# A change to a kernel

A Trainium2 kernel in Tile. Each change is traced through the code before it is run; then its result is given, and at the end why.

## The inputs

From the reference program:

~~~python
D_MODEL = 1024
BATCH = 1
SEQ = 1024
DEPTH = 1
SSD_HEADS = 16
SSD_HEAD_DIM = 64
SSD_INNER = SSD_HEADS * SSD_HEAD_DIM
SSD_GROUPS = 2
SSD_STATE = 128
SSD_BC = SSD_GROUPS * SSD_STATE
SSD_CONV = 4
SSD_CONV_DIM = SSD_INNER + 2 * SSD_BC
SSD_CHUNK = 128
DT_MIN = 0.001
DT_MAX = 0.1
ATT_HEADS = 16
ATT_KV_HEADS = 4
ATT_HEAD_DIM = 64
ATT_INNER = ATT_HEADS * ATT_HEAD_DIM
IDX_HEADS = 8
IDX_DIM = 64
TOPK_MAX = 256
Q_BLOCK = 128
MIX_WIDTH = SSD_INNER + ATT_INNER
IN_SPLITS = (SSD_INNER, SSD_CONV_DIM, SSD_HEADS,
             ATT_INNER, ATT_KV_HEADS * ATT_HEAD_DIM, ATT_KV_HEADS * ATT_HEAD_DIM,
             IDX_HEADS * IDX_DIM, IDX_DIM, IDX_HEADS)
D_IN_PROJ = sum(IN_SPLITS)
D_FF = 2816
FFN_CONV = 3
LN_EPS = 1e-5
RMS_EPS = 1e-5
DEEPNORM_ALPHA = (2 * DEPTH) ** 0.25
DEEPNORM_BETA = (8 * DEPTH) ** -0.25
kernel_name = "hymba_ssd_dsa_convffn_deepnorm"
_first_inputs = setup_inputs
_narrow_inputs = setup_inputs
~~~

The reference program's inputs, by name, type and shape:

~~~text
x: float32 [1, 1024, 1024]
w_in: float32 [1, 1024, 4696]
ssd_conv_w: float32 [1, 4, 1536]
ssd_conv_b: float32 [1, 1536]
dt_bias: float32 [1, 16]
a_log: float32 [1, 16]
d_skip: float32 [1, 16]
ssd_norm_g: float32 [1, 1024]
idx_k_norm_g: float32 [1, 64]
idx_k_norm_b: float32 [1, 64]
w_out: float32 [1, 2048, 1024]
ln1_g: float32 [1, 1024]
ln1_b: float32 [1, 1024]
ffn_w_up: float32 [1, 1024, 5632]
ffn_conv_w: float32 [1, 3, 5632]
ffn_conv_b: float32 [1, 5632]
ffn_w_down: float32 [1, 2816, 1024]
ln2_g: float32 [1, 1024]
ln2_b: float32 [1, 1024]
~~~

## The kernel

This version passes the check below. Parts that the changes do not touch are left out, as marked.

~~~python
from contextlib import ExitStack
import concourse.bass as bass
import concourse.tile as tile
from concourse import mybir
from concourse._compat import with_exitstack
from concourse.masks import make_identity
F32 = mybir.dt.float32
F32R = mybir.dt.float32r
BF16 = mybir.dt.bfloat16
I32 = mybir.dt.int32
AF = mybir.ActivationFunctionType
OP = mybir.AluOpType
P = 128
L = 1024
D = 1024
NB = L // P
NK = D // P
PROJ = 4696
Z0, XBC0, DT0, Q0, K0, V0, QI0, KI0 = 0, 1024, 2560, 2576, 3600, 3856, 4112, 4624
DFF = 2816
NF = DFF // P
TOPK = 256
ALPHA = 2.0 ** 0.25
EPS = 1e-5
FILL = -3.0e38
BIG = 2.0 ** 100
ATT_SCALE = 0.125
ATT_PRIO = 500
ATT_STEP = 5.5
SSD_PRIO = 100
KDEL = 11
PRE = 2
TK = 2
MN = 5
EV_PRIO = 300
PAIRS = ((0, 7), (1, 6), (2, 5), (3, 4))
QA = 2
WB = 2
LNP = 6
TAILS = (3, 4)
WAT = 2
WAS = 1
TPT = ('tp', 'tp', 'ip')
QP = 2
CHAINS = (((7, "act"), (6, "dve")), ((5, "act"), (2, "act"), (4, "dve"), (3, "dve")))
def key_chunks(w):
    if w <= 512:
        return [(0, w)]
    return [(0, w // 2), (w // 2, w // 2)]
@with_exitstack
def hybrid_layer(ctx, tc, x, w_in, ssd_conv_w, ssd_conv_b, dt_bias, a_log, d_skip, ssd_norm_g,
# ... lines 52 to 59 left out
    consts = ctx.enter_context(tc.tile_pool(name="consts", bufs=1))
    pool = ctx.enter_context(tc.tile_pool(name="pool", bufs=1))
    psum = ctx.enter_context(tc.tile_pool(name="psum", bufs=1, space=bass.MemoryType.PSUM))
    dram = ctx.enter_context(tc.tile_pool(name="dram", bufs=1, space=bass.MemoryType.DRAM))
    BUFS = {"wr": 3, "wh": 3, "wl": 3, "t4": 18, "wo": 8, "pp": 8, "pt": 3, "tx": 4}
    S2, EV = 5, 2
    PBUFS = {"ip": 2, "lg": 3, "tp": 2, "pv": 1}
    def big(name, dtype=F32, shape=(P, 1024), tag="t4"):
        return pool.tile(list(shape), dtype, name=name, tag=tag, bufs=BUFS[tag])
    def bank(name, tag, shape=(P, 512)):
        return psum.tile(list(shape), F32, name=name, tag=tag, bufs=PBUFS[tag])
    def small(name, shape, dtype=F32, bufs=2):
        return pool.tile(list(shape), dtype, name=name, tag=name, bufs=bufs)
    def mid(name, dtype=F32, shape=(P, 512), tag="s2"):
        return pool.tile(list(shape), dtype, name=name, tag=tag, bufs=S2 if tag == "s2" else EV)
    def f(t):
        return t.bitcast(F32)
    def bcast_row(src, n, offset=0):
        return bass.AP(tensor=src.tensor, offset=src.offset + offset, ap=[[0, P], [1, n]])
# ... lines 79 to 82 left out
    ident = consts.tile([P, P], F32, name="ident")
# ... lines 84 to 86 left out
    tri = consts.tile([P, P], F32, name="tri")
    nc.gpsimd.affine_select(tri, ones, pattern=[[1, P]], compare_op=OP.is_ge, fill=0.0, base=0,
                            channel_multiplier=-1)
    cmask = consts.tile([P, 2 * P], BF16, name="cmask")
# ... lines 91 to 93 left out
    eps_t = consts.tile([P, 1], F32, name="eps")
    nc.vector.memset(eps_t, EPS)
    q_dr = dram.tile([D, L], F32, name="q_dr")
    k_dr = dram.tile([256, L], F32, name="k_dr")
    y_dr = dram.tile([2 * D, L], F32, name="y_dr")
    r_dr = dram.tile([L, D], F32, name="r_dr")
    h_dr = dram.tile([L, D], F32, name="h_dr")
    v_dr = dram.tile([L, 256], F32, name="v_dr")
    z_dr = dram.tile([L, D], F32, name="z_dr")
    a_dr = dram.tile([P, P], F32, name="a_dr")
    g_dr = dram.tile([DFF // 2, 3, 512], F32, name="g_dr")
    gs_dr = dram.tile([DFF // 2, 2, 4, 512], F32, name="gs_dr")
    def split(raw, hi, lo, on_pool=False, lo_on_dve=False):
        if on_pool:
            nc.gpsimd.tensor_scalar(hi, raw, 1.0, 1.0, op0=OP.mult, op1=OP.mult)
        else:
            nc.scalar.activation(hi, raw, AF.Copy)
        (nc.vector if lo_on_dve else nc.gpsimd).tensor_tensor(lo, raw, f(hi), op=OP.subtract)
    def w_cols(src, c0, n, width, on_pool=False):
        raw = big("w_raw", tag="wr", shape=(P, NK, P))
        pieces = c0 if isinstance(c0, list) else [(c0, n)]
        at = 0
        for col, m in pieces:
            nc.sync.dma_start(raw[:, :, at:at + m], bass.AP(
                tensor=src.tensor, offset=src.offset + col, ap=[[width, P], [P * width, NK], [1, m]]))
            at += m
        hi = big("w_hi", F32R, tag="wh", shape=(P, NK, P))
        lo = big("w_lo", F32R, tag="wl", shape=(P, NK, P))
        split(raw[:, :, :at], hi[:, :, :at], lo[:, :, :at], on_pool)
        return hi, lo, at
    def w_rows(src, k0, nk, c0, n, width, tags=("wh", "wl"), on_pool=False, lo_on_dve=False):
        raw = big("w_raw", tag="wr", shape=(P, nk, n))
        nc.sync.dma_start(raw, bass.AP(tensor=src.tensor, offset=src.offset + k0 * P * width + c0,
                                       ap=[[width, P], [P * width, nk], [1, n]]))
        hi = big("w_hi", F32R, tag=tags[0], shape=(P, nk, n))
        lo = big("w_lo", F32R, tag=tags[1], shape=(P, nk, n))
        split(raw, hi, lo, on_pool, lo_on_dve)
        return hi, lo
    def three(ps, ah, al, bh, bl, start, stop, onto=False):
        nc.tensor.matmul(ps, ah, bh, start=start, stop=False, skip_group_check=onto)
        nc.tensor.matmul(ps, ah, bl, start=False, stop=False, skip_group_check=onto)
        nc.tensor.matmul(ps, al, bh, start=False, stop=stop, skip_group_check=onto)
    def cols_half(w, mov, half, tag="ip"):
        hi, lo, m = w
        ps = bank("proj", tag)
        for k in range(NK):
            three(ps[:m], hi[:, k, :m], lo[:, k, :m], mov[0](half, k), mov[1](half, k), k == 0, k == NK - 1)
        return ps
# ... lines 142 to 147 left out
    dtb = consts.tile([P, 16], F32, name="dtb")
    nc.sync.dma_start(dtb, bcast_row(dt_bias, 16))
    alg = consts.tile([P, 16], F32, name="alg")
    nc.sync.dma_start(alg, bcast_row(a_log, 16))
    dsk = consts.tile([P, 16], F32, name="dsk")
# ... lines 153 to 172 left out
        ps = cols_half(w_small, xt, half)
# ... lines 174 to 176 left out
        ps = bank("sgp", "tp")
# ... lines 178 to 181 left out
    def layer_norm_stats(src, n, mv):
        st = small("bnst", (P, 2, 6))
        nst = (n + 511) // 512
        for j in range(nst):
            nc.vector.bn_stats(st[:, j, :], src[:, j * 512:min(n, j * 512 + 512)])
        nc.vector.bn_aggr(mv, st[:, :nst, :])
    wq = consts.tile([P, NB, 8], F32, name="wq")
    nc.vector.tensor_scalar(wq, tok[:, :, 80:88], 8.0 ** -0.5, None, op0=OP.mult)
    mv8 = consts.tile([P, NB, 2], F32, name="mv8")
    rs8 = consts.tile([P, NB], F32, name="rs8")
# ... lines 192 to 205 left out
        ps = bank("kip", "tp")
# ... lines 207 to 232 left out
        ps = bank("acsps", "tp")
# ... lines 234 to 249 left out
    PACK = [(7,), (6,), (5,), (4, 2), (3,)]
# ... lines 251 to 275 left out
    def topk_gen():
        thr, val, cand = [], [], []
        for e, ch in enumerate(CHAINS):
            thr.append(consts.tile([P, len(ch)], F32, name=f"thr{e}"))
            val.append(consts.tile([P, len(ch)], F32, name=f"val{e}"))
# ... lines 281 to 286 left out
        top, at, tile16 = {}, 2048, None
# ... lines 288 to 326 left out
        m3 = consts.tile([P, 512], BF16, name="mask3")
# ... lines 328 to 330 left out
        zero = consts.tile([P, 1], F32, name="zero1")
# ... lines 332 to 366 left out
    STAGES = ([("k", 0), ("k", 1), ("q", 0), ("q", 1), ("q", 2), ("c", 8), ("c", 10)],
# ... lines 368 to 379 left out
    def load_ahead(n):
        while stream and len(ready) < n:
            sp = stream.pop(0)
            ready.append(w_cols(w_in, sp[1], P, PROJ, on_pool=True) if sp[0] == "c" else
                         w_rows(w_in, sp[2], 4, sp[1], 256, PROJ, on_pool=True))
    def next_w(ahead=1):
        load_ahead(1)
        w = ready.pop(0)
        load_ahead(ahead)
        return w
# ... lines 390 to 402 left out
    cw = consts.tile([P, 68], F32, name="cw")
    ps = bank("cwps", "tp")
    nc.tensor.transpose(ps[:, :68], crow[:68], ident[:68, :68])
    nc.scalar.activation(cw, ps[:, :68], AF.Copy)
    def qk_tile(dst, t, halves=(0, 1), w=None):
        w = w or next_w()
        for half in halves:
            ps = cols_half(w, xt, half)
            o = mid("qkout", tag="ev")
            with tc.high_priority(EV_PRIO):
                nc.scalar.activation(o, ps, AF.Copy)
            nc.scalar.dma_start(dst[t * P:(t + 1) * P, half * 512:half * 512 + 512], o)
            yield
    bc = {}
    xs = [[], []]
    def conv_tile(j):
# ... lines 419 to 434 left out
        else:
# ... lines 436 to 439 left out
            for c4 in range(2):
                ps = bank("xsp", "tp")
                for c in range(4):
                    nc.tensor.transpose(ps[:, c * P:(c + 1) * P], t[:, (c4 * 4 + c) * P:(c4 * 4 + c + 1) * P], ident)
                for c in range(2):
                    nc.scalar.activation(xs[g][c4 * 2 + c][:, :, jj * P:(jj + 1) * P],
                                         ps[:, c * 256:c * 256 + 256].rearrange("p (c n) -> p c n", c=2), AF.Copy)
    def heads(ap, g, c):
        return ap[:, c, g * 8:g * 8 + 8][:, :, None].to_broadcast([P, 8, 64])
    def hv(t):
        return t.rearrange("p (h n) -> p h n", h=8)
    def ssd_gen(g, tag):
        dt, acs, eacs, cd, dd = decays
        bt, ct = bc[8 + g], bc[10 + g]
        state = None
        for c in range(NB):
            cs = slice(c * P, (c + 1) * P)
            if c % 4 == 0:
                ps = bank("btp", "tp")
                for j in range(4):
                    nc.tensor.transpose(ps[:, j * P:(j + 1) * P], bt[:, (c + j) * P:(c + j + 1) * P], ident)
                btok = mid("btok", shape=(P, 4, P))
                nc.scalar.activation(btok, ps.rearrange("p (j n) -> p j n", j=4), AF.Copy)
            ab = big("acsb", tag=tag, shape=(P, 8, P))
            nc.sync.dma_start(ab, bass.AP(tensor=a_dr.tensor, offset=a_dr.offset + (c * 16 + g * 8) * P,
# ... lines 465 to 469 left out
            nc.scalar.activation(lm, lm, AF.Exp, scale=-1.0)
            ps = bank("cbps", "tp")
            nc.tensor.matmul(ps[:, :P], bt[:, cs], ct[:, cs], start=True, stop=True)
            cb = small("cbm", (P, P))
            nc.vector.tensor_tensor(cb, ps[:, :P], tri, op=OP.mult)
            nc.vector.tensor_tensor(lm, lm, cb[:, None, :].to_broadcast([P, 8, P]), op=OP.mult)
            xc = xs[g][c // 2][:, c % 2, :]
            xd = [mid("xdt"), mid("xdd") if c < NB - 1 else None]
            nc.gpsimd.tensor_tensor(hv(xd[0]), hv(xc), heads(dt, g, c), op=OP.mult)
            if c < NB - 1:
                nc.gpsimd.tensor_tensor(hv(xd[1]), hv(xc), heads(dd, g, c), op=OP.mult)
            skip = mid("skip")
            nc.gpsimd.tensor_tensor(hv(skip), hv(xc), dsk[:, g * 8:g * 8 + 8][:, :, None].to_broadcast([P, 8, 64]),
                                    op=OP.mult)
            yield
            if c:
                po = bank("yoff", "lg")
                nc.tensor.matmul(po, ct[:, cs], state, start=True, stop=True)
                off = mid("off")
                nc.vector.tensor_tensor(hv(off), hv(po), heads(eacs, g, c), op=OP.mult)
                nc.gpsimd.tensor_tensor(skip, skip, off, op=OP.add)
            if c < NB - 1:
                pst = bank("stps", "lg")
                nc.tensor.matmul(pst, btok[:, c % 4, :], xd[1], start=True, stop=True)
                new = mid("state")
                if c:
                    nc.gpsimd.tensor_tensor(hv(new), hv(state), heads(cd, g, c), op=OP.mult)
# ... lines 497 to 499 left out
                state = new
            py = bank("yps", "lg")
            for h in range(8):
                nc.tensor.matmul(py[:, h * 64:h * 64 + 64], lm[:, h, :], xd[0][:, h * 64:h * 64 + 64],
                                 start=True, stop=True)
            nc.vector.tensor_tensor(xc, py, skip, op=OP.add)
            yield
    def gate_gen(g):
        ssq = small("ssq", (P, NB))
        for b in range(NB):
            bs = slice(b * P, (b + 1) * P)
            zs = mid("zs")
            nc.sync.dma_start(zs, z_dr[bs, g * 512:g * 512 + 512])
            nc.scalar.activation(zs, zs, AF.Silu)
            y = xs[g][b // 2][:, b % 2, :]
            (nc.vector if g else nc.gpsimd).tensor_tensor(y, y, zs, op=OP.mult)
            sq = mid("sq")
            nc.scalar.activation(sq, y, AF.Square, accum_out=ssq[:, b:b + 1])
            if b % 2:
                yield
        rst = small("rst", (P, NB))
        nc.scalar.activation(rst, ssq, AF.Sqrt, bias=eps_t, scale=1.0 / 512)
        nc.vector.reciprocal(rst, rst)
        for b in range(NB):
            y = xs[g][b // 2][:, b % 2, :]
            nc.vector.tensor_scalar(y, y, rst[:, b:b + 1], None, op0=OP.mult)
        for j in range(4):
            for half in range(2):
                ps = bank("yT", "tp")
                for b in range(4):
                    bb = half * 4 + b
                    nc.tensor.transpose(ps[:, b * P:(b + 1) * P], xs[g][bb // 2][:, bb % 2, j * P:(j + 1) * P], ident)
                o = mid("qkout", tag="ev")
                nc.scalar.activation(o, ps, AF.Copy, scale=cw[:, 60 + g * 4 + j:61 + g * 4 + j])
                nc.scalar.dma_start(y_dr[(g * 4 + j) * P:(g * 4 + j + 1) * P, half * 512:half * 512 + 512], o)
            yield
    v2 = [None] * 4
    def tok_proj_gen(c0, act, dst, d0):
        w = [next_w(1), next_w(0)]
        yield
        for b in range(NB):
            if b == 4:
                load_ahead(1)
            bs, ts = slice(b * P, (b + 1) * P), slice(b % 4 * P, b % 4 * P + P)
            ps = bank("tps", "ip")
            for k in range(NK):
                wh, wl = w[k // 4]
                three(ps[:, :256], xt[0](b // 4, k)[:, ts], xt[1](b // 4, k)[:, ts], wh[:, k % 4, :], wl[:, k % 4, :], k == 0, k == NK - 1)
            o = small("tout", (P, 256))
            with tc.high_priority(EV_PRIO):
                nc.scalar.activation(o, ps[:, :256], act)
            nc.scalar.dma_start(dst[bs, d0:d0 + 256], o)
            if b % 2 == 1:
                yield
    def v_load():
        for i in range(2):
            raw = big("vraw", tag="wr", shape=(P, 4, 256))
            nc.sync.dma_start(raw, bass.AP(tensor=v_dr.tensor, offset=v_dr.offset + 4 * i * P * 256,
                                           ap=[[256, P], [P * 256, 4], [1, 256]]))
            for j in range(4):
                if j % 2 == 0:
                    v2[i * 2 + j // 2] = big("v2", F32R, (P, 2, 4, P))
                t = v2[i * 2 + j // 2][:, j % 2]
                src = raw[:, j].rearrange("p (g n) -> p g n", g=4)
                nc.scalar.activation(t[:, :, :64], src, AF.Copy)
                nc.vector.tensor_tensor(t[:, :, 64:], src, f(t[:, :, :64]), op=OP.subtract)
    kk_ = []
    def k_load():
        for g in range(4):
            kr = big("kraw", tag="wr")
            for s in range(2):
                nc.sync.dma_start(kr[s * 64:s * 64 + 64], k_dr[g * 64:(g + 1) * 64, :])
            kh, kl = big("kh", F32R, tag="wo"), big("kl", F32R, tag="wo")
            nc.scalar.activation(kh, kr, AF.Copy, scale=-ATT_SCALE)
            nc.vector.scalar_tensor_tensor(kl, kr, -ATT_SCALE, f(kh), op0=OP.mult, op1=OP.subtract)
            kk_.append((kh, kl))
            yield
    q_ap = {}
    def q_load(b, j):
        qr = big("qraw", tag="wr", shape=(P, 8, P))
        for s in range(2):
            nc.sync.dma_start(qr[s * 64:s * 64 + 64], bass.AP(
                tensor=q_dr.tensor, offset=q_dr.offset + j * 512 * L + b * P, ap=[[L, 64], [64 * L, 8], [1, P]]))
        t = big("qst", F32R, shape=(P, 8, P))
        nc.scalar.activation(t, qr, AF.Copy)
        nc.gpsimd.tensor_tensor(t[64:], qr[64:], f(t[64:]), op=OP.subtract)
        for h in range(8):
            q_ap[b, j * 8 + h] = t[:, h, :]
    def att_unit(b, g):
# ... lines 589 to 593 left out
        for h in range(4):
            if w > 512:
                t = big("prob", tag="pp")
            elif h % 2 == 0:
                pair = big("prob", tag="pp", shape=(P, 2, 512))
                t = pair[:, 0]
            else:
                t = pair[:, 1]
            ck = key_chunks(w)
            for i, (c0, cn) in enumerate(ck):
                ps = bank("lgps", "lg")
                cw_ = max(cn, 256)
                nc.tensor.matmul(ps[:, :cw_], q_ap[b, g * 4 + h], kh[:, c0:c0 + cw_], start=True, stop=False)
                nc.tensor.matmul(ps[:, :cw_], q_ap[b, g * 4 + h], kl[:, c0:c0 + cw_], start=False, stop=True)
                last = i == len(ck) - 1
                nc.vector.tensor_tensor_reduce(t[:, c0:c0 + cn], ps[:, :cn], mask_ap[b][:, c0:c0 + cn], 1.0,
                                               -FILL if i == 0 else mx[:, 4 + h:5 + h], OP.add, OP.min,
                                               mx[:, h:h + 1] if last else mx[:, 4 + h:5 + h])
            nc.scalar.activation(t[:, :w], t[:, :w], AF.Exp, bias=mx[:, h:h + 1], scale=-1.0,
                                 accum_out=sm[:, h:h + 1])
            nc.vector.reciprocal(sm[:, 4 + h:5 + h], sm[:, h:h + 1])
            nc.gpsimd.tensor_scalar(t[:, :w], t[:, :w], sm[:, 4 + h:5 + h], 1.0, op0=OP.mult, op1=OP.mult)
            pr.append(t)
        pv = bank("pv", "pv")
        for kt in range(b + 1):
            ps = bank("ptp", TPT[kt % len(TPT)])
            for h in range(4):
                nc.tensor.transpose(ps[:, h * P:(h + 1) * P], pr[h][:, kt * P:(kt + 1) * P], ident)
            pt = big("pt", F32R, (P, 2, 512), tag="pt")
            nc.scalar.activation(pt[:, 0], ps, AF.Copy)
            nc.vector.tensor_tensor(pt[:, 1], ps, f(pt[:, 0]), op=OP.subtract)
            vv = v2[kt // 2][:, kt % 2, g, :]
            nc.tensor.matmul(pv, vv, pt[:, 0], start=kt == 0, stop=False)
            nc.tensor.matmul(pv, vv, pt[:, 1], start=False, stop=kt == b)
        o1 = mid("o1", tag="ev")[:64]
        nc.scalar.activation(o1, pv[64:], AF.Copy)
        ya = small("tout", (P, 2, P))
        pvv = pv.rearrange("p (a s n) -> p a s n", a=2, s=2)
        ov = o1.rearrange("p (a s n) -> p a s n", a=2, s=2)
        for s in range(2):
            nc.vector.tensor_tensor(ya[s * 64:s * 64 + 64], pvv[:64, :, s, :], ov[:, :, s, :], op=OP.add)
        c0 = D + g * 256
        nc.scalar.dma_start(bass.AP(tensor=y_dr.tensor, offset=y_dr.offset + c0 * L + b * P,
                                    ap=[[L, P], [P * L, 2], [1, P]]), ya)
    def y_load(row0, blocks):
        raw = big("y_raw", tag="wr", shape=(P, 4, 2, P))
        for i, b in enumerate(blocks):
            nc.sync.dma_start(raw[:, :, i, :], bass.AP(tensor=y_dr.tensor, offset=y_dr.offset + row0 * P * L + b * P,
                                                       ap=[[L, P], [P * L, 4], [1, P]]))
        hi = big("y_hi", F32R, tag="wh", shape=(P, 4, 2, P))
        lo = big("y_lo", F32R, tag="wl", shape=(P, 4, 2, P))
        split(raw, hi, lo)
        return hi, lo
    def out_gen(part, src, scale, order):
        def load(i):
            return w_rows(w_out, part * 4 + i, 1, 0, 1024, D, tags=("wh", "wl") if i < 1 else ("t4", "t4"),
                          lo_on_dve=part == 0 or i % 2 == 1)
        w = [load(i) for i in range(WB)]
        y = y_load(part * 4, order[0:2])
        w += [load(i) for i in range(WB, 4)]
        yield
        for n, b in enumerate(order):
            bs = slice(b * P, (b + 1) * P)
            if n and n % 2 == 0:
                y = y_load(part * 4, order[n:n + 2])
            for half in range(2):
                s = slice(half * 512, half * 512 + 512)
                xr = mid("xres")
                nc.sync.dma_start(xr, src[bs, s])
                ps = bank("ops", "ip")
                for k in range(4):
                    wh, wl = w[k]
                    three(ps, y[0][:, k, n % 2], y[1][:, k, n % 2], wh[:, 0, s], wl[:, 0, s], k == 0, k == 3)
                r = mid("rout")
                nc.vector.scalar_tensor_tensor(r, xr, scale, ps, op0=OP.mult, op1=OP.add)
                nc.scalar.dma_start(r_dr[bs, s], r)
            yield
    def ln_consts(g_src, b_src):
        gt, bt = big("ln_g"), big("ln_b")
        nc.sync.dma_start(gt, bcast_row(g_src, D))
        nc.sync.dma_start(bt, bcast_row(b_src, D))
        return gt, bt
    def layer_norm(r, gt, bt, on_pool, store):
        mv = small("lnmv", (P, 4))
        layer_norm_stats(r, D, mv[:, 0:2])
        nc.scalar.activation(mv[:, 2:3], mv[:, 1:2], AF.Sqrt, bias=eps_t, scale=1.0)
        nc.vector.reciprocal(mv[:, 2:3], mv[:, 2:3])
        if on_pool:
# ... lines 682 to 684 left out
            nc.vector.tensor_tensor(r, r, bt, op=OP.add)
            store(slice(0, D))
        else:
            for ns in (slice(0, 512), slice(512, 1024)):
                nc.vector.scalar_tensor_tensor(r[:, ns], r[:, ns], mv[:, 0:1], gt[:, ns], op0=OP.subtract, op1=OP.mult)
                nc.vector.scalar_tensor_tensor(r[:, ns], r[:, ns], mv[:, 2:3], bt[:, ns], op0=OP.mult, op1=OP.add)
                store(ns)
    def weave(*gens):
        live = [[g, n] for g, n in gens]
        while live:
            for item in list(live):
                for _ in range(item[1]):
                    try:
                        next(item[0])
                    except StopIteration:
                        live.remove(item)
                        break
    def steps(gen, n):
        for _ in range(n):
            try:
                next(gen)
            except StopIteration:
                return
    def chain(*gens):
        for g in gens:
            yield from g
    decays = decay_gen()
    def plan_gen(plan):
        for kind, i in plan:
            if kind == "c":
                yield from conv_tile(i)
            elif kind == "q" and QP and i >= 8 - QP:
                if i == 7:
                    ws = [next_w(1 if j < QP - 1 else 0) for j in range(QP)]
# ... lines 719 to 725 left out
            elif kind == "v":
                yield from tok_proj_gen(V0, AF.Copy, v_dr, 0)
            else:
                yield from tok_proj_gen(Z0 + i * 256, AF.Copy, z_dr, i * 256)
    def par(*gens):
        live = list(gens)
        while live:
            for g, n in list(live):
                try:
                    for _ in range(n):
                        yield next(g)
                except StopIteration:
                    live.remove((g, n))
    def idle(n):
        for _ in range(n):
            yield
    def prio(gen, off):
        while True:
            with tc.high_priority(off):
                try:
                    next(gen)
                except StopIteration:
                    return
            yield
    main = chain(plan_gen(STAGES[1]), par((plan_gen(STAGES[2]), 1), (prio(ssd_gen(0, "pp"), SSD_PRIO), 1)),
                 par((plan_gen(STAGES[3]), 1), (gate_gen(0), 1)),
                 par((plan_gen(STAGES[4]), 1), (chain(idle(KDEL), k_load()), 1), (chain(prio(ssd_gen(1, "pp"), SSD_PRIO), prio(gate_gen(1), SSD_PRIO)), 1)))
    weave((prio(score_gen(), 0), 1), (plan_gen(STAGES[0]), 1))
    weave((prio(topk_gen(), 0), TK), (main, MN))
    c_order = [(b, 2 * i + 2) for i, pair in enumerate(PAIRS) for b in pair]
    side = [(out_gen(p, src, sc, [b for b, n in o]), [o[0][1]] + [n for b, n in o]) for p, src, sc, o in
            ((0, x, ALPHA, [(b, 0) for b in range(NB)]), (1, r_dr, 1.0, [(b, 0) for b in range(NB)]), (2, r_dr, 1.0, c_order))]
    side = [(g, n) for g, need in side for n in need]
    def side_step(n, blocks):
        for _ in range(n):
            if not side or side[0][1] > blocks:
                return
            next(side.pop(0)[0])
    side_step(1, 0)
    q_load(PAIRS[0][0], 0)
    q_load(PAIRS[0][1], 0)
    v_load()
    q_load(PAIRS[0][0], 1)
    q_load(PAIRS[0][1], 1)
    side_step(PRE, 0)
    w_att = {}
    def att_w(g):
        w_att[g] = w_rows(w_out, 12 + g, 1, 0, 1024, D, tags=("wo", "wo"))
    done = 0
    for i, pair in enumerate(PAIRS):
        for g in range(4):
            for b in pair:
                with tc.high_priority(ATT_PRIO):
                    att_unit(b, g)
                done += b + 1
                while done >= ATT_STEP:
                    done -= ATT_STEP
                    side_step(1, 2 * i if g else 2 * i - 2)
            if i + 1 < len(PAIRS):
                if g == QA:
                    q_load(PAIRS[i + 1][0], 0)
                    q_load(PAIRS[i + 1][1], 0)
                if g == 3:
                    q_load(PAIRS[i + 1][0], 1)
                    q_load(PAIRS[i + 1][1], 1)
            elif g >= WAT:
                att_w(g - WAT)
    for g in range(4):
        if g not in w_att:
            side_step(WAS, NB)
            att_w(g)
    side_step(100, NB)
    fw = consts.tile([P, 192], F32, name="fw")
    frow = [mid(f"frow{i}", shape=(P, P)) for i in range(2)]
    wsrc = lambda r0, n: bass.AP(tensor=ffn_conv_w.tensor, offset=ffn_conv_w.offset + r0 * P, ap=[[P, n], [1, P]])
    nc.sync.dma_start(frow[0], wsrc(0, P))
    nc.sync.dma_start(frow[1][0:4], wsrc(P, 4))
    nc.sync.dma_start(frow[1][4:48], bass.AP(tensor=ffn_conv_b.tensor, offset=ffn_conv_b.offset, ap=[[P, 44], [1, P]]))
    for i, v in enumerate((ln1_g, ln1_b)):
        nc.sync.dma_start(frow[1][48 + 8 * i:56 + 8 * i], bass.AP(tensor=v.tensor, offset=v.offset, ap=[[P, 8], [1, P]]))
    ps = bank("fwps", "tp")
    nc.tensor.transpose(ps[:, :P], frow[0], ident)
    nc.tensor.transpose(ps[:, P:P + 64], frow[1][:64], ident[:64, :64])
    nc.scalar.activation(fw, ps[:, :192], AF.Copy)
    def operand(name, tag):
        return [[big(name + p, F32R, (P, 2, 512), tag) for _ in range(2)] for p in "hl"]
    def put(op, src, o, lo_eng):
        for k in range(2):
            dh, dl = (t[k][:, :, o:o + P] for t in op)
            nc.scalar.activation(dh, src[:, 2 * k:2 * k + 2], AF.Copy)
            lo_eng.tensor_tensor(dl, src[:, 2 * k:2 * k + 2], f(dh), op=OP.subtract)
    def k4n(t):
        return t.rearrange("p (k n) -> p k n", k=4)
    h11, h21 = operand("h11", "t4"), operand("h21", "t4")
    h22, t1, t2 = operand("h22", "t4"), operand("t1", "pp"), operand("t2", "t4")
    h_raw, t2_raw = [], [big("t2raw", tag="tx") for _ in range(2)]
    LN_ORDER = tuple(range(NB))
    y_next = y_load(12, LN_ORDER[0:2])
    raws = {}
    def pair_of(n):
        return n // 2 + n % 2 * (NF // 2)
    def up_load(j):
        if j < NF:
            raws[j] = []
            ct = pair_of(j)
            for s in range(2):
                raw = big("w_raw", tag="wr", shape=(P, NK, P))
                nc.sync.dma_start(raw, bass.AP(tensor=w_up.tensor, offset=w_up.offset + s * DFF + ct * P,
                                               ap=[[2 * DFF, P], [P * 2 * DFF, NK], [1, P]]))
                raws[j].append(raw)
    def up_gate(j):
        g = raws[j][0].rearrange("p (k2 k) n -> p k2 (k n)", k2=2)
        return [w_split(g[:, k2]) for k2 in range(2)]
    WTAG = ("tx", "tx", "wh", "wl", "wh", "wl", "wh", "wl", "pp", "pp", "wh", "wl", "pp", "pp")
    count = {"w": 0}
    def w_split(src):
        n = count["w"]
        count["w"] += 1
        t = big("w_hl", F32R, (P, 2, 512), WTAG[n] if n < 4 else WTAG[4 + (n - 4) % 10])
        nc.scalar.activation(t[:, 0], src, AF.Copy)
        nc.gpsimd.tensor_tensor(t[:, 1], src, f(t[:, 0]), op=OP.subtract)
        return t
    def column(dst, ps, k4):
        for k in range(4):
            kk = k4 * 4 + k
            nc.scalar.activation(dst[:, k * P:(k + 1) * P], ps[:, k * P:(k + 1) * P], AF.Identity,
                                 bias=fw[:, 184 + kk:185 + kk], scale=fw[:, 176 + kk:177 + kk])
    for i, b in enumerate(LN_ORDER):
        bs = slice(b * P, (b + 1) * P)
        o = (b % 4) * P
        if i % 2 == 0:
            yh, yl = y_next
            if i + 2 < NB:
                y_next = y_load(12, LN_ORDER[i + 2:i + 4])
        if i == 5:
            up_load(0)
        r = big("r1", tag="pt")
        nc.sync.dma_start(r, r_dr[bs, :])
        for n in range(2):
            ns = slice(n * 512, n * 512 + 512)
            ps = bank("ops", ("ip", "lg")[n])
            for k in range(4):
                wh, wl = w_att[k]
                three(ps, yh[:, k, i % 2], yl[:, k, i % 2], wh[:, 0, ns], wl[:, 0, ns], k == 0, k == 3)
            nc.vector.tensor_tensor(r[:, ns], r[:, ns], ps, op=OP.add)
        mv = small("lnmv", (P, 4))
        layer_norm_stats(r, D, mv[:, 0:2])
        nc.scalar.activation(mv[:, 2:3], mv[:, 1:2], AF.Sqrt, bias=eps_t, scale=1.0)
        nc.vector.reciprocal(mv[:, 2:3], mv[:, 2:3])
        nc.vector.tensor_scalar(r, r, mv[:, 0:1], mv[:, 2:3], op0=OP.subtract, op1=OP.mult)
        nc.scalar.dma_start(h_dr[bs, :], r)
        if b < 4:
            h_raw.append(big("hraw", shape=(P, 2, 512), tag="pp"))
        for k4 in range(2):
            ps = bank("hTp", "tp")
            for k in range(4):
                nc.tensor.transpose(ps[:, k * P:(k + 1) * P], r[:, (k4 * 4 + k) * P:(k4 * 4 + k + 1) * P], ident)
            hr = h_raw[b][:, k4] if b < 4 else mid("hr")
            column(hr, ps, k4)
            if b < 4:
                put((h11, h21)[k4], k4n(hr), o, (nc.vector, nc.gpsimd)[k4])
            elif k4 == 0:
                d1 = mid("d1")
                nc.vector.tensor_tensor(d1, hr, h_raw[b - 4][:, 0], op=OP.subtract)
                put(t1, k4n(d1), o, nc.gpsimd)
            else:
                d2 = t2_raw[(b - 4) // 2][:, b % 2 * 512:b % 2 * 512 + 512]
                nc.vector.tensor_tensor(d2, hr, d1, op=OP.subtract)
                put(t2, k4n(d2), o, nc.vector)
                put(h22, k4n(hr), o, nc.gpsimd)
        if i == 6:
            gates = {0: up_gate(0)}
    def w_prep(j):
        g, u = (t.rearrange("p (k2 k) n -> p k2 (k n)", k2=2) for t in raws.pop(j))
        s13, s24 = big("s13", tag="pt", shape=(P, 2, 512)), big("s24", tag="pt", shape=(P, 2, 512))
        nc.vector.tensor_tensor(s13[:, 0], u[:, 0], u[:, 1], op=OP.add)
        nc.vector.tensor_tensor(s24[:, 0], s13[:, 0], g[:, 0], op=OP.subtract)
        nc.vector.tensor_tensor(s13[:, 1], g[:, 0], u[:, 0], op=OP.subtract)
        nc.vector.tensor_tensor(s24[:, 1], g[:, 1], s24[:, 0], op=OP.subtract)
        if j not in gates:
            gates[j] = [None, None]
        out = []
        for src, w in ((g[:, 0], gates[j][0]), (s24[:, 0], None), (g[:, 1], gates[j][1]), (s13[:, 1], None),
                       (s13[:, 0], None), (u[:, 1], None), (s24[:, 1], None)):
            out.append(w or w_split(src))
        return out
    def product(ps, w, h, start):
        for k in range(4):
            ks = slice(k * P, (k + 1) * P)
            three(ps, w[:, 0, ks], w[:, 1, ks], h[0][k // 2][:, k % 2], h[1][k // 2][:, k % 2],
                  start and k == 0, k == 3, not start)
    def now(call, *a, **k):
        with tc.high_priority(EV_PRIO):
            call(*a, **k)
    def first(j, w):
        a, c1 = bank("pa", "ip"), mid("c1")
        product(a, w[0], h11, True)
        now(nc.scalar.activation, c1, a, AF.Copy)
        product(a, w[1], h21, False)
        return a, c1
    up_load(1)
    gates[1] = up_gate(1)
    firsts = {j: first(j, gates[j]) for j in range(2)}
    ws = {0: w_prep(0)}
    t3, t4 = operand("t3", "wo"), operand("t4", "wo")
    for b in range(4):
        d2 = t2_raw[b // 2][:, b % 2 * 512:b % 2 * 512 + 512]
        d3, d4 = mid("d3"), mid("d4")
        nc.vector.tensor_tensor(d3, d2, h_raw[b][:, 0], op=OP.subtract)
        put(t3, k4n(d3), b * P, nc.vector)
        nc.gpsimd.tensor_tensor(d4, h_raw[b][:, 1], d2, op=OP.subtract)
        put(t4, k4n(d4), b * P, nc.gpsimd)
    def conv_half(x_, tag, ct, half):
        v_ = bank("v", tag)
        o = half * 512
        nc.scalar.activation(v_, x_[:, o:o + 512], AF.Identity, bias=fw[:, 132 + ct:133 + ct], scale=fw[:, 88 + ct:89 + ct])
        for sft in (1, 2):
            tap = fw[:, (2 - sft) * 44 + ct:(2 - sft) * 44 + ct + 1]
            z = 0 if half else sft
            nc.vector.scalar_tensor_tensor(v_[:, z:], x_[:, o - sft + z:o + 512 - sft], tap, v_[:, z:],
                                           op0=OP.mult, op1=OP.add)
        return v_
    for j in range(NF):
        if j:
            up_load(j + 1)
        w = ws.pop(j)
        a, c1 = firsts.pop(j) if j in firsts else first(j, (w[0], w[2]))
        bb = bank("pb", "pv")
        product(bb, w[1], t2, True)
        xg, xu, gt = big("xg", tag="tx"), big("xu", tag="tx"), big("gt", tag="t4")
        u2 = mid("u2")
        now(nc.vector.tensor_tensor, u2, c1, bb, op=OP.add)
        now(nc.scalar.activation, xg[:, :512], a, AF.Copy)
        c = bank("pc", "tp")
        product(c, w[3], t3, True)
        u3 = mid("u3")
        now(nc.vector.tensor_tensor, u3, u2, c, op=OP.add)
        d = bank("pd", "lg")
        product(d, w[4], t1, True)
        now(nc.vector.tensor_tensor, xu[:, 512:], u3, d, op=OP.add)
        product(c, w[5], t4, False)
        now(nc.vector.tensor_tensor, xu[:, :512], u2, c, op=OP.add)
        product(d, w[6], h22, False)
        now(nc.vector.tensor_tensor, xg[:, 512:], u2, d, op=OP.add)
        if j + 1 < NF:
            ws[j + 1] = w_prep(j + 1)
        cg, cu = pair_of(j), NF + pair_of(j)
        for half in range(2):
            hs = slice(half * 512, half * 512 + 512)
            vu = conv_half(xu, "lg", cu, half)
            vg = conv_half(xg, ("ip", "tp")[half], cg, half)
            nc.scalar.activation(gt[:, hs], vg, AF.Silu)
            nc.vector.tensor_tensor(gt[:, hs], gt[:, hs], vu, op=OP.mult)
        rows = slice(j // 2 * P, (j // 2 + 1) * P)
        if j % 2 == 0:
            v1 = gt
            nc.scalar.dma_start(g_dr[rows, 0], v1[:, :512])
        else:
            lo1, hi1, lo2, hi2 = v1[:, :512], v1[:, 512:], gt[:, :512], gt[:, 512:]
            nc.scalar.dma_start(g_dr[rows, 1], lo2)
            q1, q2 = mid("q1", tag="ev"), mid("q2", tag="ev")
            nc.vector.tensor_tensor(q1, hi1, hi2, op=OP.add)
            nc.vector.tensor_tensor(q2, q1, lo1, op=OP.subtract)
# ... lines 989 to 991 left out
            nc.scalar.dma_start(g_dr[rows, 2], q4)
            for n, (q, hi) in enumerate(((q1, xu[:, :512]), (q2, xu[:, 512:]), (q3, xg[:, :512]), (hi2, xg[:, 512:]))):
                hi, lo = hi.bitcast(F32R), q.bitcast(F32R)
                nc.scalar.activation(hi, q, AF.Copy)
                nc.gpsimd.tensor_tensor(lo, q, f(hi), op=OP.subtract)
                nc.scalar.dma_start(gs_dr[rows, 0, n], f(hi))
                nc.scalar.dma_start(gs_dr[rows, 1, n], f(lo))
    KT = NF // 2
    def two(src, r0, step, c0, n, width, k, tag):
        m = min(2, KT - k)
        t = big("raw2", tag=tag, shape=(P, 2, 512) if n == 512 else (P, 1, 1024))
        m = m if n == 512 else 1
        nc.sync.dma_start(t[:, :m], bass.AP(tensor=src.tensor, offset=src.offset + (r0 + k * P) * width + c0,
                                            ap=[[width, P], [step, m], [1, n]]))
        return t
    keep, pend = {}, {}
    def w_two(p, k, row, c0):
        if k % 2 == 0:
            pend[p] = two(w_down, row * P, P * D, c0, 512, D, k, "wr")
        return pend[p][:, k % 2]
    def w_into(dst, k, row, c0):
        nc.sync.dma_start(dst, w_down[(row + k) * P:(row + k + 1) * P, c0:c0 + 512])
    def right(p, k):
        if p == "P1":
            t = keep[k] = big("keep", tag="t4", shape=(P, 2, 512))
            w_into(t[:, 0], k, 0, 0)
            return t[:, 0]
# ... lines 1019 to 1036 left out
    RAW = {"P1": 0, "P2": 1, "P3": 2}
    PAIR = {"P5": 0, "P6": 1, "P7": 2, "P4": 3}
    WDTAG = ("wh", "wl")
    n_prep = [0]
    def prep(p, k):
        n_prep[0] += 1
        gt = big("g_hl", F32R, (P, 2, 512), "pp")
        if p in RAW:
            if k % 2 == 0:
                pend["g"] = two(g_dr, 0, P * 3 * 512, RAW[p] * 512, 512, 3 * 512, k, "pt")
            raw = pend["g"][:, k % 2]
            nc.scalar.activation(gt[:, 0], raw, AF.Copy)
            nc.vector.tensor_tensor(gt[:, 1], raw, f(gt[:, 0]), op=OP.subtract)
        else:
            nc.sync.dma_start(f(gt), gs_dr[k * P:(k + 1) * P, :, PAIR[p]])
        w_raw = right(p, k)
        wt = big("wd_hl", F32R, (P, 2, 512), "t4" if p == "P3" else WDTAG[n_prep[0] % 2])
        nc.scalar.activation(wt[:, 0], w_raw, AF.Copy)
        nc.gpsimd.tensor_tensor(wt[:, 1], w_raw, f(wt[:, 0]), op=OP.subtract)
        return gt, wt
    def first_norm(r):
        nc.vector.tensor_tensor(r, r, g1, op=OP.mult)
        nc.vector.tensor_tensor(r, r, b1, op=OP.add)
    def h_rows(half):
        out = []
        for t in range(4):
            r = big("r2", tag="wo")
            nc.sync.dma_start(r, h_dr[(half * 4 + t) * P:(half * 4 + t + 1) * P, :])
            first_norm(r)
            out.append(r)
        return out
    def mm(ps, ops, t, first, last, onto):
        gt, wt = ops
        ts = slice(t * P, (t + 1) * P)
        three(ps, gt[:, 0, ts], gt[:, 1, ts], wt[:, 0], wt[:, 1], first, last, onto)
    def run(p, acc, onto, tail=0, done=None):
        ops = []
        for k in range(KT):
            ops.append(prep(p, k))
            if k < KT - tail:
                for t in range(4):
                    mm(acc[t], ops[k], t, k == 0 and not onto, k == KT - 1, onto)
        for t in range(4):
            for k in range(KT - tail, KT):
                mm(acc[t], ops[k], t, False, k == KT - 1, onto)
            if done:
                done(t)
    N1, N2 = slice(0, 512), slice(512, 1024)
    accs = [[bank("acc", t) for t in tags] for tags in (("ip", "ip", "tp", "tp"), ("lg", "lg", "lg", "pv"))]
    pa, pb = accs
    cu = [big("cu", tag="t4", shape=(P, 2, 512)) for _ in range(2)]
    uu = [big("uu", tag="tx", shape=(P, 2, 512)) for _ in range(2)]
    c1, u2 = ([x[t // 2][:, t % 2] for t in range(4)] for x in (cu, uu))
    u3 = c1
    def stats(st, n, r):
        nc.vector.bn_stats(st[:, n, :], r[:, n * 512:n * 512 + 512])
    def last_norm(r, st, b):
        bs = slice(b * P, (b + 1) * P)
        mv = small("lnmv", (P, 4))
        stats(st, 1, r)
        nc.vector.bn_aggr(mv[:, 0:2], st)
        nc.scalar.activation(mv[:, 2:3], mv[:, 1:2], AF.Sqrt, bias=eps_t, scale=1.0)
        nc.vector.reciprocal(mv[:, 2:3], mv[:, 2:3])
        for ns in (N1, N2):
            nc.vector.scalar_tensor_tensor(r[:, ns], r[:, ns], mv[:, 0:1], g2[:, ns], op0=OP.subtract, op1=OP.mult)
            nc.vector.scalar_tensor_tensor(r[:, ns], r[:, ns], mv[:, 2:3], b2[:, ns], op0=OP.mult, op1=OP.add)
            nc.scalar.dma_start(out[bs, ns], r[:, ns])
    st8 = [small(f"st{b}", (P, 2, 6), bufs=1) for b in range(NB)]
    run("P1", pa, False)
    for t in range(4):
        now(nc.scalar.activation, c1[t], pa[t], AF.Copy)
    g1, b1 = ln_consts(ln1_g, ln1_b)
    r1 = h_rows(0)
    run("P2", pa, True)
    g2, b2 = ln_consts(ln2_g, ln2_b)
    for t in range(4):
        now(nc.vector.scalar_tensor_tensor, r1[t][:, N1], r1[t][:, N1], ALPHA, pa[t], op0=OP.mult, op1=OP.add)
        stats(st8[t], 0, r1[t])
    run("P6", pb, False)
    for t in range(4):
        now(nc.vector.tensor_tensor, u2[t], c1[t], pb[t], op=OP.add)
    r2 = h_rows(1)
    run("P7", pa, False)
    for t in range(4):
        now(nc.vector.tensor_tensor, u3[t], u2[t], pa[t], op=OP.add)
    run("P4", pa, True)
    for t in range(4):
        nc.vector.scalar_tensor_tensor(r2[t][:, N1], r2[t][:, N1], ALPHA, u2[t], op0=OP.mult, op1=OP.add)
# ... lines 1125 to 1133 left out
    def finish_tile(t):
        nc.vector.tensor_tensor(r1[t][:, N2], r1[t][:, N2], pb[t], op=OP.add)
        last_norm(r1[t], st8[t], t)
    run("P3", pb, True, 6, finish_tile)
_INS = ["x", "w_in", "ssd_conv_w", "ssd_conv_b", "dt_bias", "a_log", "d_skip", "ssd_norm_g", "idx_k_norm_g",
        "idx_k_norm_b", "w_out", "ln1_g", "ln1_b", "ffn_w_up", "ffn_conv_w", "ffn_conv_b", "ffn_w_down",
        "ln2_g", "ln2_b"]
_OUTS = [((1, 1024, 1024), "float32")]
def kernel(**inputs):
# ... lines 1143 to 1149 left out
    for name in _INS:
        a = _np.ascontiguousarray(inputs[name])
        arrays[f"in_{name}_dram"] = a
        args.append(nc.dram_tensor(f"in_{name}_dram", a.shape, _mybir.dt.from_np(a.dtype), kind="ExternalInput").ap())
    for i, (shape, dtype) in enumerate(_OUTS):
        dt = _mybir.dt.from_np(_np.dtype(dtype))
        args.append(nc.dram_tensor(f"out_{i}_dram", shape, dt, kind="ExternalOutput").ap())
# ... lines 1157 to 1161 left out
~~~

## The check

Each version is built for the chip and then run in the instruction-level simulator with its race detector on. The run must end, and the outputs must be finite and agree with the reference within bounds. A version can fail by a data race, a semaphore race, a deadlock, NaN or inf, wrong values, a read of memory that it has not written, or a refusal by the build. The simulator fills memory that was never written with NaN and refuses most reads of bytes that still belong to an earlier tile. Tile gives a tile its slot at its first write; tiles of one tag take their slots in the order in which the code first writes them, while other ready work may be reordered; a deadlock over slots is found when the kernel is built.

## Change 1, to the kernel above

~~~diff
--- before.py
+++ after.py
@@ -635,13 +635,13 @@
         c0 = D + g * 256
         nc.scalar.dma_start(bass.AP(tensor=y_dr.tensor, offset=y_dr.offset + c0 * L + b * P,
                                     ap=[[L, P], [P * L, 2], [1, P]]), ya)
-    def y_load(row0, blocks):
+    def y_load(row0, blocks, tags=("wh", "wl")):
         raw = big("y_raw", tag="wr", shape=(P, 4, 2, P))
         for i, b in enumerate(blocks):
             nc.sync.dma_start(raw[:, :, i, :], bass.AP(tensor=y_dr.tensor, offset=y_dr.offset + row0 * P * L + b * P,
                                                        ap=[[L, P], [P * L, 4], [1, P]]))
-        hi = big("y_hi", F32R, tag="wh", shape=(P, 4, 2, P))
-        lo = big("y_lo", F32R, tag="wl", shape=(P, 4, 2, P))
+        hi = big("y_hi", F32R, tag=tags[0], shape=(P, 4, 2, P))
+        lo = big("y_lo", F32R, tag=tags[1], shape=(P, 4, 2, P))
         split(raw, hi, lo)
         return hi, lo
     def out_gen(part, src, scale, order):
@@ -794,7 +794,10 @@
         if g not in w_att:
             side_step(WAS, NB)
             att_w(g)
-    side_step(100, NB)
+    def part2_for(b):
+        while len(side) > NB - 1 - [c for c, n in c_order].index(b):
+            next(side.pop(0)[0])
+    part2_for(0)
     fw = consts.tile([P, 192], F32, name="fw")
     frow = [mid(f"frow{i}", shape=(P, P)) for i in range(2)]
     wsrc = lambda r0, n: bass.AP(tensor=ffn_conv_w.tensor, offset=ffn_conv_w.offset + r0 * P, ap=[[P, n], [1, P]])
@@ -817,18 +820,17 @@
     def k4n(t):
         return t.rearrange("p (k n) -> p k n", k=4)
     h11, h21 = operand("h11", "t4"), operand("h21", "t4")
-    h22, t1, t2 = operand("h22", "t4"), operand("t1", "pp"), operand("t2", "t4")
-    h_raw, t2_raw = [], [big("t2raw", tag="tx") for _ in range(2)]
+    h_raw, t2_raw = [], []
     LN_ORDER = tuple(range(NB))
-    y_next = y_load(12, LN_ORDER[0:2])
+    y_next = y_load(12, LN_ORDER[0:2], ("tx", "tx"))
     raws = {}
     def pair_of(n):
         return n // 2 + n % 2 * (NF // 2)
-    def up_load(j):
+    def up_load(j, parts=(0, 1)):
         if j < NF:
-            raws[j] = []
+            raws.setdefault(j, [])
             ct = pair_of(j)
-            for s in range(2):
+            for s in parts:
                 raw = big("w_raw", tag="wr", shape=(P, NK, P))
                 nc.sync.dma_start(raw, bass.AP(tensor=w_up.tensor, offset=w_up.offset + s * DFF + ct * P,
                                                ap=[[2 * DFF, P], [P * 2 * DFF, NK], [1, P]]))
@@ -850,15 +852,38 @@
             kk = k4 * 4 + k
             nc.scalar.activation(dst[:, k * P:(k + 1) * P], ps[:, k * P:(k + 1) * P], AF.Identity,
                                  bias=fw[:, 184 + kk:185 + kk], scale=fw[:, 176 + kk:177 + kk])
+    def product(ps, w, h, start):
+        for k in range(4):
+            ks = slice(k * P, (k + 1) * P)
+            three(ps, w[:, 0, ks], w[:, 1, ks], h[0][k // 2][:, k % 2], h[1][k // 2][:, k % 2],
+                  start and k == 0, k == 3, not start)
+    def now(call, *a, **k):
+        with tc.high_priority(EV_PRIO):
+            call(*a, **k)
+    def first(j, w):
+        a, c1 = bank("pa", "ip"), mid("c1")
+        product(a, w[0], h11, True)
+        now(nc.scalar.activation, c1, a, AF.Copy)
+        product(a, w[1], h21, False)
+        return a, c1
+    firsts = {}
     for i, b in enumerate(LN_ORDER):
         bs = slice(b * P, (b + 1) * P)
         o = (b % 4) * P
         if i % 2 == 0:
             yh, yl = y_next
             if i + 2 < NB:
-                y_next = y_load(12, LN_ORDER[i + 2:i + 4])
+                y_next = y_load(12, LN_ORDER[i + 2:i + 4], ("wh", "wl") if i else ("tx", "tx"))
+        part2_for(b)
+        if i == 4:
+            t2_raw += [big("t2raw", tag="tx") for _ in range(2)]
+            h22, t1, t2 = operand("h22", "t4"), operand("t1", "pp"), operand("t2", "t4")
+            up_load(0)
         if i == 5:
-            up_load(0)
+            gates = {0: up_gate(0)}
+            up_load(1, (0,))
+        if i == 6:
+            gates[1] = up_gate(1)
         r = big("r1", tag="pt")
         nc.sync.dma_start(r, r_dr[bs, :])
         for n in range(2):
@@ -868,6 +893,8 @@
                 wh, wl = w_att[k]
                 three(ps, yh[:, k, i % 2], yl[:, k, i % 2], wh[:, 0, ns], wl[:, 0, ns], k == 0, k == 3)
             nc.vector.tensor_tensor(r[:, ns], r[:, ns], ps, op=OP.add)
+        if i >= 6:
+            firsts[i - 6] = first(i - 6, gates[i - 6])
         mv = small("lnmv", (P, 4))
         layer_norm_stats(r, D, mv[:, 0:2])
         nc.scalar.activation(mv[:, 2:3], mv[:, 1:2], AF.Sqrt, bias=eps_t, scale=1.0)
@@ -893,8 +920,6 @@
                 nc.vector.tensor_tensor(d2, hr, d1, op=OP.subtract)
                 put(t2, k4n(d2), o, nc.vector)
                 put(h22, k4n(hr), o, nc.gpsimd)
-        if i == 6:
-            gates = {0: up_gate(0)}
     def w_prep(j):
         g, u = (t.rearrange("p (k2 k) n -> p k2 (k n)", k2=2) for t in raws.pop(j))
         s13, s24 = big("s13", tag="pt", shape=(P, 2, 512)), big("s24", tag="pt", shape=(P, 2, 512))
@@ -909,24 +934,8 @@
                        (s13[:, 0], None), (u[:, 1], None), (s24[:, 1], None)):
             out.append(w or w_split(src))
         return out
-    def product(ps, w, h, start):
-        for k in range(4):
-            ks = slice(k * P, (k + 1) * P)
-            three(ps, w[:, 0, ks], w[:, 1, ks], h[0][k // 2][:, k % 2], h[1][k // 2][:, k % 2],
-                  start and k == 0, k == 3, not start)
-    def now(call, *a, **k):
-        with tc.high_priority(EV_PRIO):
-            call(*a, **k)
-    def first(j, w):
-        a, c1 = bank("pa", "ip"), mid("c1")
-        product(a, w[0], h11, True)
-        now(nc.scalar.activation, c1, a, AF.Copy)
-        product(a, w[1], h21, False)
-        return a, c1
-    up_load(1)
-    gates[1] = up_gate(1)
-    firsts = {j: first(j, gates[j]) for j in range(2)}
     ws = {0: w_prep(0)}
+    up_load(1, (1,))
     t3, t4 = operand("t3", "wo"), operand("t4", "wo")
     for b in range(4):
         d2 = t2_raw[b // 2][:, b % 2 * 512:b % 2 * 512 + 512]
~~~

### Trace

1. The hunks, in order.
   - `y_load` gains `tags`; its hi/lo tiles may come from another tag than `wh`/`wl`.
   - `side_step(100, NB)` becomes `part2_for(0)`. The rest of part 2 is spread over the LN loop (`r_dr`, tags `wr`, `wh`, `wl`, `t4`, `s2`, bank tag `ip`).
   - `h22, t1, t2` and `t2_raw` are created at `i == 4`; the first `y_load` takes `tx`.
   - `up_load` gains `parts` and uses `setdefault`.
   - `product`, `now`, `first` move above the loop. In the loop, `y_next` takes `tx` at i=0, `part2_for(b)` is added, `up_load(0)` comes at 4, `up_gate(0)` and half of `up_load(1)` at 5, `up_gate(1)` at 6.
   - `firsts[i - 6]` is computed at i=6 and 7 (tags `ip`, `s2`).
   - The old `up_gate(0)`, the old `first` block and `up_load(1)` go; `up_load(1, (1,))` follows `w_prep(0)`.

2. Does `r_dr[bs]` get read before part 2 wrote it? `c_order` lists 0,7,1,6,2,5,3,4. Part 2 contributes nine entries: setup plus eight blocks. `while len(side) > NB - 1 - index` leaves 7 entries for b=0 (index 0), so setup and block 0 have run. b=1 (index 2) leaves 5, b=2 (index 4) leaves 3, b=3 (index 6) leaves 1, b=4 (index 7) leaves 0. Blocks 5, 6 and 7 have indices 5, 3 and 1, done by then. Every `nc.scalar.dma_start(r_dr[bs, s], r)` is therefore traced before `nc.sync.dma_start(r, r_dr[bs, :])` of that block, and Tile orders the two through the DRAM tile. Nine `next` calls meet nine yields, so no StopIteration arises.

3. Do the `wh` slots (3) suffice? Part 2 holds its weight W (i=0 of `load`) and one y tile. Trips:
   - up to i=0: W and Y(0,7).
   - i=1: index 1 finishes Y(0,7), index 2 loads Y(1,6).
   - i=2: part 3 loads Y(4,5) into the slot of Y(0,7). `part2_for(2)` runs index 3, ending Y(1,6), then index 4 loads Y(2,5) there.
   - i=3: index 5 ends Y(2,5), index 6 loads Y(3,4).
   - i=4: `y_load(12, LN_ORDER[6:8])` is written before `part2_for(4)`. Slots hold W, Y(4,5) and Y(3,4): all three taken.

   The same count holds for `wl`.

4. Is that i=4 wait a cycle? The hi/lo writes of Y(6,7) need W's or Y(3,4)'s slot, released by the matmuls of index 7, traced just after. Index 7 is n=7, odd, so it calls no `y_load`; it needs `xres`/`rout` in `s2`, an `ip` bank, W, the `t4` weights and Y(3,4), all loaded already. Nothing it needs comes later in the `wh`, `wl` or `wr` order. Its work is ready and may be scheduled ahead of the waiting split. The raw tile of Y(6,7) occupies one `wr` slot meanwhile, which index 7 does not use. The unchanged code also relies on such a wait: `w_prep(0)` makes the split n=8, `WTAG[8]` is `pp`, while `h_raw` (4) and `t1` (4) fill all eight `pp` slots until the d3/d4 loop traced afterwards. So a slot wait on later-traced readers is resolved when those readers are independent, as here.

5. `tx` has 4 slots. The first two y pairs take all four. Pair (0,1) is last read at i=1, pair (2,3) at i=3. First writes then come in this order: `t2_raw[0]` at b=4, two gate splits at i=5 (`WTAG[0]`, `WTAG[1]`), `t2_raw[1]` at b=6. That is four tiles into four slots already freed by earlier-traced matmuls. Each is 4 KiB per partition, as the tag's largest tiles, so no size grows.

6. `t4` has 18 slots. Part 2 holds six weight tiles (`load` i=1..3). `h11` and `h21` are four each, first written at b=0: 14. `h22` and `t2`, eight more, are first written at b=4; the weights end at index 7, which precedes them. The steady total becomes 16 as before. Earlier holders of the tag in attention have all their printed reads traced before this point; mask and score lines are left out, but the changed lines do not extend them.

7. `wr` has 3 slots. At i=4: Y(6,7) raw, then g0 and u0. At i=5 g1 needs the raw's slot, released by the split, which step 4 shows does run. g0 and u0 stay until `w_prep(0)`, which reads no wr tile but these. u1 is loaded after `w_prep(0)` and no further `y_load` exists (i=6 fails `i + 2 < NB`). `raws[1]` is [g, u] by then, since `setdefault` keeps the list; `w_prep(1)` at j=0 unpacks two tiles. The condition `if j: up_load(j + 1)` never loads 1 again.

8. Do the new early products read complete operands? `first(0, gates[0])` at i=6 reads `h11`, `h21`; their four columns o=0,128,256,384 are written at b=0..3. `gates[0]` is bound at i=5, `gates[1]` at i=6 before `first(1)` at i=7. `w_split` counts stay 0..3, so gate 1 uses `wh`/`wl`, where at i=6 W, Y(3,4) and Y(4,5) are finished and Y(6,7) is live: two of three.

9. PSUM `ip` has two banks. At i=6 `ops` ends with the r add; `pa` 0 then stays held until j=0. At i=7 `ops` takes the other bank and, after its add, `pa` 1 takes that. Until `a` of j=0 is copied to `xg`, no other `ip` tile is written; `hTp` uses `tp`, the second `ops` uses `lg`. Each open group owns its bank, so another group's `first_mm` cannot clear its bits; the Trainium skill's PSUM page says the clear covers the whole 2 KiB bank. The read into `c1`, after the first product's stop, is ordered by Tile between the two products, and the second product has start False, so it adds onto set bits.

10. `s2` has 5 slots. Two `c1` tiles live from i=6 and i=7 to j=0 and j=1. Beside them a trip needs `hr`, `d1`, `hr`: five at most, each short one freed within its trip. d3 and d4 then cycle through the remaining three. `frow` tiles end at their transposes before the loop.

11. Names: `h22`, `t1`, `t2` and `t2_raw` exist before the b=4 puts; `product`, `now`, `first` close over `h11`, `h21` and `bank`. `t3`/`t4` in `wo` still follow the last `w_att` read at i=7. No operand type changes: `tx` hi/lo are F32R SBUF tiles written by ScalarE and GpSimd, as in `w_split`.

12. The riskiest access is the Y(6,7) write at i=4 with `wh` and `wl` full; it closes on `if n and n % 2 == 0`, which keeps index 7 from asking for a slot. A residual chance remains that the builder's scheduler orders that wait badly. The forecast is that the version passes.

Verdict before the run: it passes the check (chance of passing: 85 in 100).

### Result

The version passed the check. It also gave the right result on a Trainium2 chip.

## Why change 1 passed

A near version deadlocked:

~~~text
DeadlockException: Deadlock detected!
Tile w_raw_10039 (needed by I-10040, InstDMACopy from kernel.py::835) is waiting for a slot of tag 'wr' of pool 'pool' (bufs=3); all of that tag's slots are held by w_raw_10037, w_raw_9953, w_raw_9955.
Tile pa_10151 (needed by I-10153, InstMatmult from kernel.py::133) is waiting for a slot of tag 'ip' of pool 'psum' (bufs=2); all of that tag's slots are held by ops_10043, ops_10123.
If the tiles on a line above must be live at the same time, raise bufs= for their tag or give some of them another tag.
  line 1165, in kernel: with _tile.TileContext(nc, schedule_with_timeline_sim=True) as tc, tc.manual_schedule(engines={_mybir.EngineType.SP}):
~~~

From that version to this one:

~~~diff
--- before.py
+++ after.py
@@ -827,9 +827,9 @@
     def pair_of(n):
         return n // 2 + n % 2 * (NF // 2)
-    def up_load(j):
+    def up_load(j, parts=(0, 1)):
         if j < NF:
-            raws[j] = []
+            raws.setdefault(j, [])
             ct = pair_of(j)
-            for s in range(2):
+            for s in parts:
                 raw = big("w_raw", tag="wr", shape=(P, NK, P))
                 nc.sync.dma_start(raw, bass.AP(tensor=w_up.tensor, offset=w_up.offset + s * DFF + ct * P,
@@ -882,5 +882,5 @@
         if i == 5:
             gates = {0: up_gate(0)}
-            up_load(1)
+            up_load(1, (0,))
         if i == 6:
             gates[1] = up_gate(1)
@@ -936,4 +936,5 @@
         return out
     ws = {0: w_prep(0)}
+    up_load(1, (1,))
     t3, t4 = operand("t3", "wo"), operand("t4", "wo")
     for b in range(4):
~~~

The tightest place is tag `wr`, with three slots. `up_load(0)` puts g0 and u0 there, and their last reads are in `w_prep(0)`, written after the LN loop. The third slot, freed by the split of the last `y_load`'s raw tile, goes to g1 at `i == 5`. No slot is left for u1 until `w_prep(0)` has run. `up_load(1, (0,))` loads only g1, and `up_load(1, (1,))` stands after `ws = {0: w_prep(0)}`.

The near version wrote `up_load(1)` at `i == 5`. Its message fits: w_raw_10039 (u1) waits while w_raw_10037 (likely g1), w_raw_9953 and w_raw_9955 (likely g0 and u0) hold the tag. The builder line names `tc.manual_schedule` for SP, so SP likely keeps code order. Then `nc.sync.dma_start(r, r_dr[bs, :])` of i=5 stands behind u1. ops_10043 cannot be added into `r`, its `ip` bank stays held, and pa_10151 waits. `w_prep(0)` likely cannot free g0 and u0: its `s13` and `s24` use tag `pt`, first written in code order after the blocked `r1` tiles. The message lists no `pt` wait.

The deciding rule, that a wait for three full slots deadlocks when the reads that free them depend on loads queued behind the waiting one, comes from the code and the message.

The trace in hindsight. Step 7 decided it: it counts g0, u0 and g1 in three `wr` slots and places u1 after `w_prep(0)`. It did not ask what an earlier u1 load would block, the SP loads of `r` and the `pt` order, so the near failure's full cycle is absent.

Steps 1 to 4 are false about part 2: none of it is left for the LN loop. `side` has 27 entries. Three run before attention, 22 in the attention loop with `ATT_STEP` 5.5, and the two `side_step(WAS, NB)` calls run the last two, blocks 3 and 4. `side` is then empty, so no `part2_for` call advances anything. Step 2's order of `r_dr` still holds. At i=4 only Y(4,5) is live in `wh` and `wl`, so the wait that step 4 argues about does not arise, and its conclusion stands for that reason.

Step 12's riskiest access is false for the same reason: `wh` and `wl` are not full there, so the pass tells nothing about a wait for them there. Step 6 partly rested on left-out attention lines, and its six part 2 weight tiles have their last reads before the loop, so its count of 14 is too high.

To carry over. When a weight load is moved ahead of the code that frees its tag, count the tag's slots at that point, and check which later loads on the same queue, here those of `r`, the freeing code itself depends on.
